# A change to a kernel

A Trainium2 kernel in raw Bass for eight cores. Each change is traced through the code before it is run; then its result is given, and at the end why.

## The inputs

From the reference program:

~~~python
D_MODEL = 1024
BATCH = 8
SEQ = 2048
DEPTH = 1
DEC_BATCH = 128
DEC_SEQ = 8
PAST_LEN = 16384
N_MEM = 256
GLA_HEADS = 4
GLA_DK = D_MODEL // 2 // GLA_HEADS
GLA_DV = D_MODEL // GLA_HEADS
GLA_QK = GLA_HEADS * GLA_DK
GLA_V = GLA_HEADS * GLA_DV
GLA_GATE_RANK = 16
GLA_TAU = 16.0
RET_HEADS = 4
RET_DK = D_MODEL // 2 // RET_HEADS
RET_DV = D_MODEL // RET_HEADS
RET_QK = RET_HEADS * RET_DK
RET_V = RET_HEADS * RET_DV
XA_HEADS = 4
XA_DH = D_MODEL // XA_HEADS
D_FF = 4 * D_MODEL
CHUNK = 64
ROPE_BASE = 10000.0
EPS = 1e-6
IN_WIDTHS = (GLA_QK, GLA_QK, GLA_V, GLA_V, GLA_GATE_RANK, RET_QK, RET_QK, RET_V, RET_V, D_MODEL, D_MODEL)
N_IN = 2 * GLA_QK + 2 * GLA_V + GLA_GATE_RANK + 2 * RET_QK + 2 * RET_V + 2 * D_MODEL
def setup_inputs(seed: int = 0) -> dict:
    key = jax.random.key(seed)
    ks = jax.random.split(key, 32)
    f32 = jnp.float32
    def w(k, shape, fan_in):
        return jax.random.normal(k, shape, f32) * (fan_in ** -0.5)
    def gain(k, shape):
        return 1.0 + 0.01 * jax.random.normal(k, shape, f32)
    return {
        "x_prompt": jax.random.normal(ks[0], (BATCH, SEQ, D_MODEL), f32),
        "x_sample": jax.random.normal(ks[1], (DEC_BATCH, DEC_SEQ, D_MODEL), f32),
        "state_gla": 0.1 * jax.random.normal(ks[2], (DEPTH, DEC_BATCH, GLA_HEADS, GLA_DK, GLA_DV), f32),
        "state_ret": 0.1 * jax.random.normal(ks[3], (DEPTH, DEC_BATCH, RET_HEADS, RET_DK, RET_DV), f32),
        "cache_mem_k": jax.random.normal(ks[4], (DEPTH, DEC_BATCH, N_MEM, XA_HEADS, XA_DH), f32),
        "cache_mem_v": jax.random.normal(ks[5], (DEPTH, DEC_BATCH, N_MEM, XA_HEADS, XA_DH), f32),
        "mem_prompt": jax.random.normal(ks[6], (BATCH, N_MEM, D_MODEL), f32),
        "w_in": w(ks[7], (DEPTH, D_MODEL, N_IN), D_MODEL),
        "w_gla_a2": w(ks[8], (DEPTH, GLA_GATE_RANK, GLA_QK), GLA_GATE_RANK),
        "b_gla_a": 0.01 * jax.random.normal(ks[9], (DEPTH, GLA_QK), f32),
        "g_gla_head": gain(ks[10], (DEPTH, GLA_HEADS, GLA_DV)),
        "g_ret_head": gain(ks[11], (DEPTH, RET_HEADS, RET_DV)),
        "w_mix_out": w(ks[12], (DEPTH, D_MODEL, D_MODEL), D_MODEL),
        "w_xq": w(ks[13], (DEPTH, D_MODEL, D_MODEL), D_MODEL),
        "w_xk": w(ks[14], (DEPTH, D_MODEL, D_MODEL), D_MODEL),
        "w_xv": w(ks[15], (DEPTH, D_MODEL, D_MODEL), D_MODEL),
        "w_xo": w(ks[16], (DEPTH, D_MODEL, D_MODEL), D_MODEL),
        "g_mem": gain(ks[17], (DEPTH, D_MODEL)),
        "w_up": w(ks[18], (DEPTH, D_MODEL, D_FF), D_MODEL),
        "w_down": w(ks[19], (DEPTH, D_FF, D_MODEL), D_FF),
        "g_pre_mix": gain(ks[20], (DEPTH, D_MODEL)),
        "g_post_mix": gain(ks[21], (DEPTH, D_MODEL)),
        "g_pre_xa": gain(ks[22], (DEPTH, D_MODEL)),
        "g_post_xa": gain(ks[23], (DEPTH, D_MODEL)),
        "g_pre_ffn": gain(ks[24], (DEPTH, D_MODEL)),
        "g_post_ffn": gain(ks[25], (DEPTH, D_MODEL)),
    }
~~~

## The kernel

This version passes the check below. Parts that the changes do not touch are left out, as marked.

~~~python
import numpy as np
from contextlib import ExitStack
import concourse.bass as bass
import concourse.mybir as mybir
from concourse.bass_utils import run_bass_kernel_spmd
F32 = mybir.dt.float32
BF16 = mybir.dt.bfloat16
AF = mybir.ActivationFunctionType
ALU = mybir.AluOpType
AX = mybir.AxisListType
D = 1024
EPS = 1e-6
# ... lines 13 to 46 left out
    def up(self, *key):
        self.n += 1
        self.at[key] = self.n
        return self.sem, 1
# ... lines 51 to 109 left out
def emit(nc, consts, known, book):
# ... lines 111 to 163 left out
    with ExitStack() as ph:
# ... lines 165 to 193 left out
        m.T = [ms([128, 512], F32) for _ in range(2)]
# ... lines 195 to 246 left out
        t2.p = [ms([128, 4, 256], BF16) for _ in range(2)]
        t2.KV += [ms([128, 2, D], BF16) for _ in range(NKV - 4)]
        t2.tmp = [ms([128, D], F32) for _ in range(2)]
        t2.xn = [ms([128, D], BF16) for _ in range(5)]
        t2.hf = [ms([128, 8, 128], BF16) for _ in range(2)]
        t2.gpost["g_post_xa"] = ms([128, D], F32)
        t2.mx = ms([128, 12], F32)
        t2.sm = ms([128, 12], F32)
        t2.rc = ms([128, 12], F32)
        t2.Zq = [ms([128, 8, 128], BF16) for _ in range(NZ)]
        t2.qTs = ms([128, 8, 128], BF16)
        t2.ps = ms([128, 4, 256], BF16)
        t2.pTs = ms([128, 8, 128], BF16)
        t2.junk = ms([128, D], BF16)
    t3 = Mem()
    with ExitStack() as ph:
        def ms(shape, dt):
            return sb(shape, dt, ph)
        UP0 = ms([128, 3, 8, 512], BF16)
        t3.hT = ms([128, 4, 8, 128], BF16)
        t3.DN = [ms([128, 4, D], BF16) for _ in range(5)]
        t3.uT = ms([128, 32, 512], BF16)
        t3.sq = [ms([128, 512], BF16) for _ in range(2)]
        t3.DN += [ms([128, 4, D], BF16) for _ in range(2)]
        t3.x = [ms([128, D], F32) for _ in range(3)]
        t3.tmp = [ms([128, D], F32) for _ in range(2)]
        t3.g = ms([128, D], F32)
        t3.junk = ms([128, D], BF16)
    def w_up_piece(f):
        if f < 3:
            return UP0[:, f, :, :]
        s, o = ((2, f - 3), (0, f - 5), (1, 0))[(f - 3) // 2]
        return W[:, s, 4 * o:4 * o + 4, :].rearrange("p k n -> p (k n)").rearrange("p (k n) -> p k n", n=512)
    def w_dn_piece(f):
        if f == 0:
            return W[:, 1, 4:8, :]
        return t3.DN[f - 1][:]
    phase = Phases(sig)
    ld_c = sig("ld_const"); ld_gp = sig("ld_premixrow"); ld_cb = sig("ld_constbf"); ld_x = [sig("ld_x%d" % i) for i in range(3)]
    ld_w = [sig("ld_wslot%d" % i) for i in range(3)]; ld_gain = {a: sig("ld_gain" + a) for a in "GR"}
    ld_S = [sig("ld_state%d" % q) for q in range(4)]; st_S = [sig("st_state%d" % q) for q in range(4)]
    st_m = [sig("st_merged%d" % i) for i in range(3)]; st_kv = [sig("st_memkv%d" % i) for i in range(2)]
    st_fin = {a: sig("st_finalstate" + a) for a in "GR"}
    p_nT = sig("p_normT"); p_c = sig("p_proj"); p_T = sig("p_qkT"); p_S = sig("p_scores")
    p_U = sig("p_update"); p_o = sig("p_out")
    a_sq = sig("a_sumsq"); a_gal = sig("a_gal"); a_z = sig("a_expz"); a_ln = sig("a_softplus")
    a_eb = sig("a_expcum"); a_gx = sig("a_expdecay"); a_T = sig("a_tanh"); a_v = sig("a_v")
    a_Sb = sig("a_statecast"); a_ss = sig("a_headsumsq"); a_fin = sig("a_finalstate")
    a_mk = sig("a_memkv"); a_hT = sig("a_hT"); a_qkT = sig("a_retqkT")
    d_0 = sig("d_init"); d_xn = sig("d_xn"); d_hT = sig("d_hT"); d_sc = sig("d_scan"); d_q = sig("d_q")
    d_k = sig("d_k"); d_rot = sig("d_rotparts"); d_T = sig("d_qkT"); d_AT = sig("d_AT"); d_P = sig("d_state")
    d_u = sig("d_gateprod"); d_w = sig("d_gate"); d_bn = sig("d_bnstats"); d_mA = sig("d_glaout")
    d_Zk = sig("d_maskedkeys"); d_on = sig("d_retout"); d_m = sig("d_merged")
    g_0 = sig("g_init"); g_rs = sig("g_rstd"); g_b = sig("g_midcum"); g_rot = sig("g_rot"); g_G = sig("g_gain")
    g_t = sig("g_step")
    ld_t = sig("ld_tailconst"); ld_m = [sig("ld_merged%d" % i) for i in range(3)]; ld_r = [sig("ld_resid%d" % i) for i in range(8)]
    st_x = [sig("st_resid%d" % i) for i in range(8)]; st_h = [sig("st_ffnin%d" % i) for i in range(2)]
    ld_kv = [sig("ld_kv%d" % i) for i in range(NKV)]; ld_xs = sig("ld_samplex"); st_xs = sig("st_samplex"); ld_v = sig("ld_promptv"); ld_up = [sig("ld_up%d" % i) for i in range(8)]
    ld_dn = [sig("ld_dn%d" % i) for i in range(8)]; ld_h = sig("ld_ffnin"); ld_x2 = [sig("ld_x2_%d" % i) for i in range(3)]
    st_y = [sig("st_y%d" % i) for i in range(3)]
    p_tr = sig("p_transposes"); p_mm = sig("p_tileout"); p_xq = sig("p_xq"); p_sc = sig("p_xscore"); p_pv = sig("p_xov")
    p_up = sig("p_up"); p_dn = sig("p_down")
    a_2 = sig("a_post"); a_xq = sig("a_xq"); a_ex = sig("a_xexp"); a_pv = sig("a_xov"); a_kT = sig("a_kT"); a_up = sig("a_square"); a_xn = sig("a_xn")
    d_2 = sig("d_post"); d_tr = sig("d_transposed"); d_xq = sig("d_xq"); d_mx = sig("d_max"); d_p = sig("d_probs"); d_pv = sig("d_xov")
    d_up = sig("d_up")
    g_2 = sig("g_rstd2"); g_x = sig("g_resid"); g_z = sig("g_maskq")
    def hT_done(n):
        return a_hT(n) if n % 2 else d_hT(n)
    def pl(c):
        return PLACE[c] % 4
    def drained(c):
        t = c[0]
        if t == "gal":
            return a_gal(c[1])
        if t == "z":
            return a_z(c[1], c[2])
        if t == "q":
            return d_q(c[1])
        if t == "k":
            return d_k(c[1])
# ... lines 327 to 333 stand in the diff
    def load_index(u):
        return 2 * u[0] + (u[1] == "R")
    def wslot(n):
        return W[:, n % 3, :, :]
    def is_core(u):
        return u is not None and u[1] in "GR"
    def before(u, kinds="GR"):
        i = UNITS.index(u) - 1
        while i >= 0 and UNITS[i][1] not in kinds:
            i -= 1
        return UNITS[i] if i >= 0 else None
    def before_same(u):
        i = UNITS.index(u) - 1
        while i >= 0 and not (UNITS[i][1] == u[1] and (UNITS[i][2] < 4) == (u[2] < 4)):
            i -= 1
        return UNITS[i] if i >= 0 else None
    def out_read(u, hf):
        if u[2] == 4:
            return d_on(u, 0) if u[1] == "R" else d_mA(u, 0)
        return d_on(u, 2 * hf + 1) if u[1] == "R" else d_mA(u, 2 * hf + 1)
    def state_read(u, hf):
        if u[2] == 4:
            return d_P(u, 13 if hf == 0 else 15)
        return d_P(u, 2 * hf + 1)
    SAMPLES = [u for u in UNITS if u[2] == 4]
    def gal_rows(j, n=17):
        p0 = 32 * (j % 4)
        return m.galT[p0:p0 + n, :]
    def gal_of(j, n):
        return gal_rows(j, n)[:, 0:512] if j < 4 else gal_rows(j, n)[:, 512:640]
    TILES = [(b, i) for b in range(5) for i in range(ntile(b))]
    ST = (4, 0)
    MORD = [ST] + TILES[:16]
    FORD = TILES[:15] + [ST, (3, 3)]
    SEQ_K = [(0, 1, 2), (3, 4, 5), (6, 7), ()]
    SEQ_V = [[(0, 1, 2), (3, 4, 5), (6, 7), ()], [(8, 9, 10), (11, 12, 13), (14, 15), ()]]
    def k_seqs(b, i):
        return [8 * b + j for j in SEQ_K[i]] if b < 2 else []
    def v_seqs(b, i):
        return SEQ_V[b - 2][i] if b >= 2 else ()
    def tn(t):
        return 4 * t[0] + t[1]
    def pe_chunk(pe, c):
        n = PLACE[c]
        b = n % 4
        if n >= 4:
            pe.wait_ge(*drained(CHUNKS[n - 4]))
        t = c[0]
        if t == "gal":
            c0, nt = BLK[c[1]]
            for k in range(8):
                mm = pe.matmul(out=bank(b)[0:16, 0:nt], lhsT=m.wga[:, k, :], rhs=m.hT[:, k, c0:c0 + nt], start=(k == 0), stop=(k == 7))
        elif t == "z":
            c0, nt = BLK[c[2]]
            h = c[1]
            mm = pe.matmul(out=bank(b)[:, 0:nt], lhsT=gal_rows(c[2])[:, 640 + h * 128:640 + (h + 1) * 128], rhs=gal_of(c[2], 17), start=True, stop=True)
        elif t == "mk":
            sl = wslot(8)
            for k in range(8):
                mm = pe.matmul(out=bank(b), lhsT=m.memT[:, k, c[2] * 128:(c[2] + 1) * 128], rhs=sl[:, k, c[3] * 512:(c[3] + 1) * 512], start=(k == 0), stop=(k == 7))
        else:
            u = c[1]
            sl = wslot(load_index(u))
            c0, nt = BLK[u[2]]
            def tok(i, off, w0, w):
                for k in range(8):
                    mm = pe.matmul(out=bank(b)[:, off:off + w], lhsT=m.hT[:, k, c0 + i * 128:c0 + (i + 1) * 128], rhs=sl[:, k, w0:w0 + w], start=(k == 0), stop=(k == 7))
                return mm
            def feat(off, w0):
                for k in range(8):
                    mm = pe.matmul(out=bank(b)[:, off:off + nt], lhsT=sl[:, k, w0:w0 + 128], rhs=m.hT[:, k, c0:c0 + nt], start=(k == 0), stop=(k == 7))
                return mm
            if t == "q":
                mm = feat(0, 0)
            elif t == "k":
                mm = feat(0, 128)
            elif t == "qk" and u[1] == "G":
                feat(0, 0)
                mm = feat(128, 128)
            elif t == "qk":
# ... lines 414 to 589 left out
    def expz(act, h, j):
# ... lines 591 to 594 left out
        act.activation(out=m.E[:, c0:c0 + nt], in_=bank(pl(("z", h, j)))[:, 0:nt], func=AF.Exp, scale=-1.0).then_inc(*a_z.up(h, j))
# ... lines 596 to 598 left out
    def decays(act, h):
# ... lines 600 to 603 left out
        act.activation(out=m.gx[:], in_=m.mg[:], func=AF.Exp, scale=-1.0 / 16).then_inc(*a_gx.up(h))
    def expcum(act, u):
        h, a, b = u
        c0, nt = BLK[b]
        act.wait_ge(*g_b(h, b))
        i = UNITS.index(u)
        prev = [v for v in UNITS[:i] if v[1] == "G"]
        if prev:
            act.wait_ge(*d_k(prev[-1], "kd") if prev[-1][2] == 4 else d_k(prev[-1]))
        if b == 0 and h:
            act.wait_ge(*a_fin(h - 1))
        act.activation(out=m.eb[:, 0:nt], in_=m.E[:, c0:c0 + nt], func=AF.Exp, scale=-1.0 / 16).then_inc(*a_eb.up(u, 0))
        if b == 4 and h:
            act.wait_ge(*d_P((h - 1, "G", 4), 15))
        act.activation(out=m.enb[:, 0:nt], in_=m.E[:, c0:c0 + nt], func=AF.Exp, scale=1.0 / 16).then_inc(*a_eb.up(u, 1))
        if b == 4:
            act.activation(out=m.s_ex[:], in_=m.s_rem[:], func=AF.Exp, scale=-1.0 / 16).then_inc(*a_eb.up(u, 2))
            act.activation(out=m.s_el[:], in_=m.E[:, c0:c0 + nt].rearrange("p (j c) -> p j c", c=8)[:, :, 7], func=AF.Exp, scale=-1.0 / 16).then_inc(*a_eb.up(u, 3))
    def act_period(act, u, w):
        def cast(i):
            h, a, b = w
            act.wait_ge(*d_P(w, i - 1))
            prev = before_same(w)
            if prev is not None:
                act.wait_ge(*p_o(prev, 1))
            sc = m.gx[:, 4 * b + i:4 * b + i + 1] if a == "G" else GAMMA[h] ** 128
            act.activation(out=m.Sb[a][:, i, :], in_=m.P[a][:], func=AF.Copy, scale=sc).then_inc(*a_Sb.up(w, i))
        def cast_next():
            h, a, b = w
            act.wait_ge(*d_P(w, 3))
            if b < 3:
                if not (h == 0 and b == 0):
                    act.wait_ge(*p_o(w, 0))
                sc = m.gx[:, 4 * b + 4:4 * b + 5] if a == "G" else GAMMA[h] ** 128
                act.activation(out=m.Sb[a][:, 0, :], in_=m.P[a][:], func=AF.Copy, scale=sc).then_inc(*a_Sb.up((h, a, b + 1), 0))
            elif a == "G":
                if h:
                    act.wait_ge(*st_fin["G"](h - 1))
                act.activation(out=m.fin[:], in_=m.P["G"][:], func=AF.Copy, scale=m.eb[:, 511:512]).then_inc(*a_fin.up(h))
        def sumsq(hf):
            act.wait_ge(*p_o(w, hf))
            prev = before_same(w)
            for i in (2 * hf, 2 * hf + 1):
                if prev is not None:
                    act.wait_ge(*g_rs(prev, hf))
                own_sq(w, i)
                act.activation(out=m.junk[:], in_=bank(6 + hf)[:, (i % 2) * 256:(i % 2) * 256 + 256], func=AF.Square, accum_out=ss[:, 20 + i:21 + i]).then_inc(*a_ss.up(w, i))
        def own_sq(v, i):
            n = SQS.index((v, i))
            if n:
                act.wait_ge(*a_ss(*SQS[n - 1]))
        def qkT():
            prev = before_same(w)
            act.wait_ge(*p_T(w))
            if prev is not None:
                act.wait_ge(*p_o(prev, 1))
            act.activation(out=m.qkT[:].rearrange("p i c -> p (i c)"), in_=bank16(4), func=AF.Copy).then_inc(*a_qkT.up(w))
        def cast_states(q):
            h, a, b = w
            act.wait_ge(*ld_S[q](w))
            i = SAMPLES.index(w)
            if q >= 2:
                act.wait_ge(*p_o(w, q - 2))
            elif i:
                act.wait_ge(*p_o(SAMPLES[i - 1], q + 2))
            act.activation(out=m.SB[q % 2][:], in_=m.S[q][:], func=AF.Copy, scale=1.0 if a == "G" else GAMMA[h] ** 8).then_inc(*a_Sb.up(w, q))
        def sumsq_s():
            prev = before_same(w)
            act.wait_ge(*p_o(w, 3))
            if prev is not None:
                act.wait_ge(*g_rs(prev, 0))
            own_sq(w, 0)
            act.activation(out=m.junk[:], in_=bank(6)[:, 0:256], func=AF.Square, accum_out=ss[:, 24:25]).then_inc(*a_ss.up(w, 0))
        def chunk(c):
            b = bank(pl(c))
            t = c[0]
            if t in ("q", "k", "qk"):
                return
            if t == "z":
                expz(act, c[1], c[2])
                return
            act.wait_ge(*p_c(*c))
            if t == "rA":
# ... lines 687 to 693 stand in the diff
                if prev is not None:
                    act.wait_ge(*p_o(prev, hf if u[2] < 4 else 3))
                    act.wait_ge(*p_U(prev, hf if u[2] < 4 else 7))
                kind = "s" if u[2] == 4 else "p"
                dst = m.s_v[:] if u[2] == 4 else m.v[u[1]][:, 2 * hf:2 * hf + 2, :].rearrange("p i v -> p (i v)")
                sc = 1.0 if u[1] == "G" else m.vsc[kind][:, u[0]:u[0] + 1]
                act.activation(out=dst, in_=b[:, 0:256] if u[2] == 4 else b, func=AF.Copy, scale=sc).then_inc(*a_v.up(u, hf))
            else:
                j = (2 * c[2] + c[3]) % 2
                if c[2]:
                    act.wait_ge(*st_kv[c[3]](c[1], 0))
                else:
                    act.wait_ge(*(a_eb((3, "G", 1), 1) if c[1] == "MK" else st_kv[c[3]]("MK", 1)))
                act.activation(out=m.kf[j], in_=b, func=AF.Copy).then_inc(*a_mk.up(*c[1:]))
        mine = []
        if w is not None and w[2] < 4:
            if w[1] == "R":
                qkT()
                mine = [lambda: cast(1), lambda: cast(2), lambda: cast(3), cast_next]
            else:
                mine = [lambda: cast(1), lambda: cast(2), lambda: cast(3), cast_next, lambda: sumsq(0), lambda: None, lambda: sumsq(1)]
        elif w is not None:
            cast_states(0)
            cast_states(1)
            mine = [lambda: cast_states(2), lambda: cast_states(3)]
            if w[1] == "G":
                mine += [lambda: None, lambda: None, lambda: None, lambda: None, sumsq_s]
        if u is not None:
            if u[1:] == ("R", 0) and u[0]:
                expcum(act, (u[0], "G", 4))
            if u[1] == "R" and u[2] in (1, 2):
                expcum(act, (u[0], "G", u[2] + 1))
            if u[1] == "R" and u[2] == 3 and u[0] < 3:
                softplus(act, u[0] + 1)
            for c in _chunks_of(u):
                chunk(c)
                if mine and c[0] in ("rA", "v", "mk"):
                    mine.pop(0)()
        while mine:
            mine.pop(0)()
        if u is not None:
            if u == FIRST:
                decays(act, 0)
                expcum(act, (0, "G", 0))
            if u == (0, "G", 0):
                expcum(act, (0, "G", 4))
            if u[1:] == ("G", 4):
                expcum(act, (u[0], "G", 1))
            if u[1:] == ("R", 3) and u[0] < 3:
                decays(act, u[0] + 1)
                expcum(act, (u[0] + 1, "G", 0))
    SQS = [(v, i) for v in UNITS if v[1] == "G" for i in range(ntile(v[2]))]
    tanh_order = [c[1:] for c in CHUNKS if c[0] == "rA"]
    def tanh_index(c):
        return tanh_order.index(c[1:])
    def dve_mixer(dve):
        dve.memset(m.galT[:, 0:640], 1.0).then_inc(*d_0.up("galT"))
        dve.memset(m.Zq[:], 0.0).then_inc(*d_0.up("Zq"))
        dve.wait_ge(*ld_gp("all"))
        for n in range(19):
            t = n
            if n == 17:
                dve.wait_ge(*ld_c("all"))
            dve.wait_ge(*g_rs("mix", n))
            if n >= 2:
                dve.wait_ge(*p_nT(n - 2))
            gain = m.gmem if t >= 17 else m.gpre[:]
            dve.scalar_tensor_tensor(out=m.xn[n % 2][:], in0=m.x[n % 3][:], scalar=rs[:, n:n + 1], in1=gain, op0=ALU.mult, op1=ALU.mult).then_inc(*d_xn.up(t))
            if n and (n - 1) % 2 == 0:
                hT_copy(dve, n - 1)
        hT_copy(dve, 18)
        for n, u in enumerate(UNITS):
            w = UNITS[n - 1] if n and is_core(UNITS[n - 1]) else None
            dve_period(dve, u, w)
        dve_period(dve, None, UNITS[-1])
    def hT_copy(eng, n):
        eng.wait_ge(*p_nT(n))
        dst = m.hT[:, :, n * 128:(n + 1) * 128] if n < 17 else m.memT[:, :, (n - 17) * 128:(n - 16) * 128]
        src = bank16(4 + n % 4).rearrange("p (k t) -> p k t", k=8)
        if n % 2:
            eng.activation(out=dst, in_=src, func=AF.Copy).then_inc(*a_hT.up(n))
        else:
            eng.tensor_copy(out=dst, in_=src).then_inc(*d_hT.up(n))
    def scans(dve, h, ts=range(17)):
        dve.wait_ge(*a_ln(h))
        for t in ts:
            x = m.E[:, t * 128:(t + 1) * 128]
            dve.tensor_tensor_scan(out=x, data0=m.first["p" if t < 16 else "s"][:], data1=x, initial=0.0, op0=ALU.mult, op1=ALU.add).then_inc(*d_sc.up(h, t))
    def dve_period(dve, u, w):
        h = u[0] if u is not None else None
        def zq():
            return bass.AP(m.Zq, 0, [[NSB * 128, 128], [128 + 8, NSB], [1, 8]])
        def seq(ap):
            return ap.rearrange("p (j c) -> p j c", j=NSB)
        def chunk_q(c):
            b = bank(pl(c))
            dve.wait_ge(*p_c(*c))
            prev = before_same(u)
            if c[0] == "q":
                dve.wait_ge(*a_eb(u, 0))
                if prev is not None:
                    dve.wait_ge(*p_o(prev, 1))
                dve.scalar_tensor_tensor(out=m.qe[:], in0=b, scalar=128.0 ** -0.5, in1=m.eb[:], op0=ALU.mult, op1=ALU.mult).then_inc(*d_q.up(u))
            elif c[0] == "k":
                dve.wait_ge(*a_eb(u, 1))
                dve.tensor_tensor(out=m.ke[:], in0=b, in1=m.enb[:], op=ALU.mult).then_inc(*d_k.up(u))
            elif u[1] == "G":
                dve.wait_ge(*a_eb(u, 2))
                i = SAMPLES.index(u)
                dve.wait_ge(*(p_o(SAMPLES[i - 1], 3) if i else d_0("Zq")))
                dve.scalar_tensor_tensor(out=zq(), in0=seq(b[:, 0:128]), scalar=128.0 ** -0.5, in1=seq(m.eb[:, 0:128]), op0=ALU.mult, op1=ALU.mult).then_inc(*d_q.up(u))
                dve.tensor_tensor(out=m.s_ke[:], in0=b[:, 128:256], in1=m.enb[:, 0:128], op=ALU.mult).then_inc(*d_k.up(u))
                dve.tensor_tensor(out=m.s_kd[:], in0=b[:, 128:256], in1=m.s_ex[:], op=ALU.mult).then_inc(*d_k.up(u, "kd"))
            else:
                hf = c[2]
                n = 2 if u[2] < 4 else 1
                t0 = 4 * u[2] + 2 * hf
                z = b[:, 0:256 * n].rearrange("p (i r d) -> p i r d", i=n, r=4)
                rots = rot_order.index((u, hf))
                if rots:
                    dve.wait_ge(*g_rot(*rot_order[rots - 1]))
                for j, (dst, tab) in enumerate(((m.ra, m.cos), (m.rb, m.sin))):
                    dve.tensor_tensor(out=dst[:, 0:n, :].rearrange("p i (r d) -> p i r d", r=4), in0=z,
                                      in1=tab[:, t0:t0 + n, :].unsqueeze(2).to_broadcast([128, n, 4, 64]), op=ALU.mult).then_inc(*d_rot.up(u, hf, j))
        def gate(c):
            i = c[2]
# ... lines 820 to 832 stand in the diff
                dve.wait_ge(*p_T(w))
                if prev is not None:
                    dve.wait_ge(*p_U(prev, 1))
                dve.tensor_copy(out=m.kT[:], in_=bank16(4)[:, 0:512]).then_inc(*d_T.up(w))
            elif w[1] == "G":
                dve.wait_ge(*p_T(w))
                masked_keys(bank16(4)[:, 0:128])
            elif w[2] == 4:
                dve.wait_ge(*p_T(w))
                dve.wait_ge(*p_o(SAMPLES[SAMPLES.index(w) - 1], 3))
                dve.tensor_copy(out=zq(), in_=seq(bank16(4)[:, 0:128])).then_inc(*d_T.up(w, "q"))
                dve.tensor_copy(out=m.s_kT[:], in_=bank16(4)[:, 128:256]).then_inc(*d_T.up(w, "k"))
                masked_keys(m.s_qk[:, 128:256])
        def masked_keys(src):
            i = SAMPLES.index(w)
            if i:
                dve.wait_ge(*p_U(SAMPLES[i - 1], 7))
            dve.tensor_tensor(out=m.Zk[:], in0=src.unsqueeze(1).to_broadcast([128, 4, 128]),
                              in1=m.ind4[:].unsqueeze(2).to_broadcast([128, 4, 128]), op=ALU.mult).then_inc(*d_Zk.up(w))
        def mask():
            prev = before_same(w)
            bk = bank(5)
            dve.wait_ge(*p_S(w))
            if w[2] == 4:
                if SAMPLES.index(w):
                    dve.wait_ge(*p_o(SAMPLES[SAMPLES.index(w) - 1], 3))
                dve.tensor_tensor(out=m.s_AT[:], in0=bk[:, 0:128], in1=m.caus["s"][:], op=ALU.mult).then_inc(*d_AT.up(w))
            else:
                if prev is not None:
                    dve.wait_ge(*p_o(prev, 1))
                dve.tensor_tensor(out=m.AT[w[1]][:], in0=bk.rearrange("p (i t) -> p i t", i=4),
                                  in1=m.caus["p"][:].unsqueeze(1).to_broadcast([128, 4, 128]), op=ALU.mult).then_inc(*d_AT.up(w))
        def state(hf):
            hw, a, b = w
            dve.wait_ge(*p_U(w, hf))
            for i in (2 * hf, 2 * hf + 1):
                U = bank(4 + hf)[:, (i % 2) * 256:(i % 2) * 256 + 256]
                P = m.P[a][:]
                if i:
                    dve.wait_ge(*a_Sb(w, i))
                    dve.wait_ge(*d_P(w, i - 1))
                if b == 0 and i == 0:
                    if hw:
                        dve.wait_ge(*(a_fin(hw - 1) if a == "G" else st_fin["R"](hw - 1)))
                    dve.tensor_copy(out=P, in_=U).then_inc(*d_P.up(w, i))
                else:
                    if i == 0:
                        dve.wait_ge(*a_Sb(w, 0))
                    sc = m.gx[:, 4 * b + i:4 * b + i + 1] if a == "G" else GAMMA[hw] ** 128
                    dve.scalar_tensor_tensor(out=P, in0=P, scalar=sc, in1=U, op0=ALU.mult, op1=ALU.add).then_inc(*d_P.up(w, i))
        def states_s(p):
            hw, a, b = w
            q = p // 2
            dve.wait_ge(*a_Sb(w, q))
            dve.wait_ge(*p_U(w, p))
            for j in (2 * p, 2 * p + 1):
                U = bank(4 + p % 2)[:, (j % 2) * 256:(j % 2) * 256 + 256]
                S = m.S[q][:, j % 4, :]
                sc = m.s_el[:, j:j + 1] if a == "G" else GAMMA[hw] ** 8
                dve.scalar_tensor_tensor(out=S, in0=S, scalar=sc, in1=U, op0=ALU.mult, op1=ALU.add).then_inc(*d_P.up(w, j))
        def stats(hf):
            hw, a, b = w
            prev = before_same(w)
            dve.wait_ge(*p_o(w, hf if b < 4 else 3))
            tiles = (2 * hf, 2 * hf + 1) if b < 4 else (0,)
            for i in tiles:
                po = bank(6 + hf)[:, (i % 2) * 256:(i % 2) * 256 + 256]
                x = m.bn[:, i, :] if b < 4 else m.s_bn[:]
                if prev is not None:
                    dve.wait_ge(*g_rs(prev, hf))
                dve.bn_stats(out=x[:, 0:6], in_=po).then_inc(*d_bn.up(w, i, 0))
            for i in tiles:
                x = m.bn[:, i, :] if b < 4 else m.s_bn[:]
                dve.wait_ge(*d_bn(w, i, 0))
                dve.bn_aggr(out=x[:, 6:8], in_=x[:, 0:6]).then_inc(*d_bn.up(w, i, 1))
            dve.wait_ge(*g_G(w, hf))
            for i in tiles:
                po = bank(6 + hf)[:, (i % 2) * 256:(i % 2) * 256 + 256]
                dst, G, x = (m.on[:, i, :], m.G["R"][:, i, :], m.bn[:, i, :]) if b < 4 else (m.s_on[:], m.s_G["R"][:], m.s_bn[:])
                dve.wait_ge(*d_bn(w, i, 1))
                dve.scalar_tensor_tensor(out=dst, in0=po, scalar=x[:, 6:7], in1=G, op0=ALU.subtract, op1=ALU.mult).then_inc(*d_on.up(w, i))
        def merge(w, hf):
# ... lines 915 to 919 left out
            for i in ((2 * hf, 2 * hf + 1) if b < 4 else (0,)):
                dst, on, mA, c = (m.mg16[:, i, :], m.on[:, i, :], m.mA[:, i, :], 28 + i) if b < 4 else (m.s_mg16[:], m.s_on[:], m.s_mA[:], 36)
                dve.wait_ge(*d_on(w, i))
                dve.wait_ge(*d_mA((hw, "G", b), i))
                dve.scalar_tensor_tensor(out=dst, in0=on, scalar=rs[:, c:c + 1], in1=mA, op0=ALU.mult, op1=ALU.add).then_inc(*d_m.up(w, i))
        def gla_out(hf):
# ... lines 926 to 929 left out
            for i in tiles:
                po = bank(6 + hf)[:, (i % 2) * 256:(i % 2) * 256 + 256]
                dst, G, c = (m.mA[:, i, :], m.G["G"][:, i, :], 20 + i) if b < 4 else (m.s_mA[:], m.s_G["G"][:], 24)
                dve.scalar_tensor_tensor(out=dst, in0=po, scalar=rs[:, c:c + 1], in1=G, op0=ALU.mult, op1=ALU.mult).then_inc(*d_mA.up(w, i))
# ... lines 934 to 1007 left out
    def rstd(pool, src, dst, scale, eps, done, key):
        n = src.shape[1]
        pool.tensor_scalar(out=src, in0=src, scalar1=scale, scalar2=eps, op0=ALU.mult, op1=ALU.add).then_inc(*g_t.up("var", *key))
        pool.wait_ge(*g_t("var", *key))
        pool.tensor_tensor(out=dst, in0=src, in1=half[:, 0:n], op=ALU.pow).then_inc(*done)
    def midcum(pool, h):
# ... lines 1014 to 1022 left out
        pool.tensor_tensor(out=m.mg[:, 1:16], in0=m.mg[:, 1:16], in1=Ep[:, 0:15, 127], op=ALU.add).then_inc(*g_b.up(h, "mg"))
# ... lines 1024 to 1035 left out
    def pool_period(pool, u, w):
        def rot(hf):
# ... lines 1038 to 1049 left out
            pool.tensor_tensor(out=q[:, :, :, 1, :], in0=B[:, :, 0], in1=A[:, :, 1], op=ALU.add).then_inc(*g_rot.up(u, hf))
        def gain(hf):
            h, a, b = u
            pool.wait_ge(*ld_gain[a](h))
            pool.wait_ge(*d_w(u, 2 * hf + 1 if b < 4 else 0))
            if b < 4:
                G = m.G[a][:, 2 * hf:2 * hf + 2, :]
                pool.tensor_tensor(out=G, in0=G, in1=m.gain[a][:].unsqueeze(1).to_broadcast([128, 2, 256]), op=ALU.mult).then_inc(*g_G.up(u, hf))
            else:
                G = m.s_G[a][:]
                pool.tensor_tensor(out=G, in0=G, in1=m.gain[a][:], op=ALU.mult).then_inc(*g_G.up(u, hf))
        def head_rstd(hf):
# ... lines 1062 to 1070 left out
            else:
# ... lines 1072 to 1078 left out
                pool.tensor_scalar(out=ss[:, r0:r0 + n], in0=x[:, :, 7], scalar1=16.0, scalar2=m.epsr[kind][:, h:h + 1], op0=ALU.mult, op1=ALU.add).then_inc(*g_t.up("var", w, hf))
# ... lines 1080 to 1108 left out
    def sp_mixer(sp):
# ... lines 1110 to 1112 left out
        def c(dst, src):
            sp.dma_start(out=dst, in_=src).then_inc(*ld_c.dma("all"))
# ... lines 1115 to 1470 left out
    def act_tail(act):
# ... lines 1472 to 1487 left out
        def xn(kind, t):
# ... lines 1489 to 1493 left out
            act.activation(out=t2.xn[k % 5][:], in_=xbuf(t)[:], func=AF.Copy, scale=rs[:, c:c + 1]).then_inc(*a_xn.up(kind, *t))
        def xq(b, c):
# ... lines 1496 to 1498 left out
            act.activation(out=t2.qT[:, c, :], in_=bank(4 + c % 2), func=AF.Copy, scale=1.0 / 16).then_inc(*a_xq.up(b, c))
# ... lines 1500 to 1517 left out
        def kt(j):
            dst = t2.KT if j < 0 else t2.KTs[j % 2]
# ... lines 1520 to 1522 left out
            act.activation(out=dst[:, 0:4, :].rearrange("p c m -> p (c m)"), in_=bank16(6 + TR_AT[("k", j, 0)] % 2), func=AF.Copy).then_inc(*a_kT.up(j))
# ... lines 1524 to 1538 left out
        act.activation(out=t2.qTs[:, 0:4, :], in_=bank(4).rearrange("p (c t) -> p c t", c=4), func=AF.Copy, scale=1.0 / 16).then_inc(*a_xq.up(4, 0))
# ... lines 1540 to 1601 left out
    def dve_tail(dve):
        def post(kind, t):
# ... lines 1604 to 1612 left out
            dve.scalar_tensor_tensor(out=t2.tmp[n % 2][:], in0=PSD[n % 2][:], scalar=rs[:, c:c + 1], in1=t2.gpost[gname][:], op0=ALU.mult, op1=ALU.mult).then_inc(*d_2.up("post", POST[kind], *t))
        def norm_t(kind, t):
# ... lines 1615 to 1618 left out
            if kind == "h":
                if i == 0 and 0 < b < 4:
                    dve.wait_ge(*p_xq(b - 1, 7))
                dst = t2.pT[:, :, 0:128] if t == ST else t2.hT[:, :, i * 128:(i + 1) * 128]
                gname = "g_pre_xa"
            else:
# ... lines 1625 to 1627 left out
                dst = t2.hf[n % 2][:]
                gname = "g_pre_ffn"
            dve.tensor_tensor(out=dst, in0=src, in1=gcol[gname][:].unsqueeze(2).to_broadcast([128, 8, 128]), op=ALU.mult).then_inc(*d_tr.up(*k))
# ... lines 1631 to 1653 left out
        def probs(b, i):
# ... lines 1655 to 1662 left out
            for h in range(4):
                dve.tensor_scalar(out=p[:, h, :], in0=p[:, h, :], scalar1=t2.rc[:, c0 + h:c0 + h + 1], scalar2=None, op0=ALU.mult).then_inc(*d_p.up(b, i, h))
        def probs_t(b, i):
# ... lines 1666 to 1669 left out
            dst = t2.pTs[:] if b == 4 else t2.pT[:, :, i * 128:(i + 1) * 128]
            dve.tensor_copy(out=dst, in_=bank16(6 + TR_AT[k] % 2).rearrange("p (c t) -> p c t", c=8)).then_inc(*d_tr.up(*k))
        def kt(j):
            dst = t2.KT if j < 0 else t2.KTs[j % 2]
# ... lines 1674 to 1676 left out
            dve.tensor_copy(out=dst[:, 4:8, :].rearrange("p c m -> p (c m)"), in_=bank16(6 + TR_AT[("k", j, 1)] % 2)).then_inc(*d_tr.up("k", j, 1))
# ... lines 1678 to 1693 left out
        dve.tensor_scalar(out=t2.qTs[:, 4:8, :], in0=bank(5).rearrange("p (c t) -> p c t", c=4), scalar1=1.0 / 16, scalar2=None, op0=ALU.mult).then_inc(*d_xq.up(4, 1))
        for t in (t1, t2_, t3_):
            norm_t("h", t)
        for b in range(4):
            for c in range(1, 8, 2):
# ... lines 1699 to 1701 left out
                dve.tensor_scalar(out=t2.qT[:, c, :], in0=bank(4 + c % 2), scalar1=1.0 / 16, scalar2=None, op0=ALU.mult).then_inc(*d_xq.up(b, c))
# ... lines 1703 to 1753 left out
    def pool_tail(pool):
# ... lines 1755 to 1760 left out
        def add(kind, t):
# ... lines 1762 to 1766 left out
            pool.tensor_tensor(out=x, in0=x, in1=t2.tmp[n % 2][:], op=ALU.add).then_inc(*g_x.up(kind, *t))
        def tiles(kind, ts, after):
            rstd_of("out", kind, ts[0])
            for n, t in enumerate(ts):
                add(kind, t)
# ... lines 1772 to 1822 left out
    FB = [(0, 4), (4, 4), (8, 3), (11, 3), (14, 3)]
    FS = [4 * p + r for p in (3, 4, 5, 6, 0, 1, 2, 7) for r in range(4)]
    def load_h(sp, b):
        if b:
            sp.wait_ge(*p_up(b - 1, FS[31]))
        n0, T = FB[b]
        for i in range(T):
# ... lines 1830 to 1839 left out
    def up_pe(pe, b, r):
        n0, T = FB[b]
# ... lines 1842 to 1847 left out
        for k in range(8):
            mm = pe.matmul(out=bank(up_bank(b, r))[:, 0:128 * T].rearrange("p (i t) -> p i t", i=T), lhsT=w[:, k, (f % 4) * 128:(f % 4) * 128 + 128],
                           rhs=t3.hT[:, 0:T, k, :], start=(k == 0), stop=(k == 7))
        mm.then_inc(*p_up.up(b, f))
    def up_act(act, b, r):
        n0, T = FB[b]
# ... lines 1854 to 1859 left out
        act.activation(out=t3.sq[r % 2][:, 0:128 * T], in_=bank(up_bank(b, r))[:, 0:128 * T], func=AF.Square).then_inc(*a_up.up(b, f))
    def up_dve(dve, b, r):
        n0, T = FB[b]
# ... lines 1863 to 1866 left out
        dve.scalar_tensor_tensor(out=t3.uT[:, f, 0:128 * T], in0=bank(up_bank(b, r))[:, 0:128 * T], scalar=0.0, in1=t3.sq[r % 2][:, 0:128 * T],
                                 op0=ALU.is_gt, op1=ALU.mult).then_inc(*d_up.up(b, f))
# ... lines 1869 to 1906 left out
    def pe_ffn(pe):
# ... lines 1908 to 1910 left out
        for b in range(5):
            n0, T = FB[b]
            nt = 128 * T
# ... lines 1914 to 1929 left out
            for i in range(2 if b == 0 else 0, T):
# ... lines 1931 to 1940 left out
    def act_ffn(act):
        n = 0
        for b in range(5):
            n0, T = FB[b]
            nt = 128 * T
            for r in range(EARLY if b == 0 else 0, 32):
                up_act(act, b, r)
            for i in range(T):
# ... lines 1949 to 1953 left out
    def dve_ffn(dve):
        n = 0
        dve.wait_ge(*ld_t("ffn"))
        for b in range(5):
            n0, T = FB[b]
            nt = 128 * T
            for r in range(EARLY if b == 0 else 0, 32):
                up_dve(dve, b, r)
            for i in range(T):
# ... lines 1963 to 1965 left out
                dve.scalar_tensor_tensor(out=t3.tmp[n % 2][:], in0=PSD[2 + n % 2][:], scalar=rs[:, n:n + 1], in1=t3.g[:], op0=ALU.mult, op1=ALU.mult).then_inc(*d_2.up("ffn", n))
                n += 1
    def pool_ffn(pool):
# ... lines 1969 to 1971 left out
        for n in range(17):
# ... lines 1973 to 1976 left out
            pool.tensor_tensor(out=t3.x[n % 3][:], in0=t3.x[n % 3][:], in1=t3.tmp[n % 2][:], op=ALU.add).then_inc(*g_x.up("ffn", n))
    def sp_ffn(sp):
# ... lines 1979 to 1989 left out
        for b in range(5):
            if b < 4:
                load_h(sp, b + 1)
            n0, T = FB[b]
            for n in range(n0, n0 + T):
# ... lines 1995 to 2036 left out
def kernel(x_prompt, x_sample, state_gla, state_ret, cache_mem_k, cache_mem_v, mem_prompt,
# ... lines 2038 to 2063 left out
    shared = {
# ... lines 2065 to 2069 left out
        "g_post_mix": f(g_post_mix)[0].reshape(1, D), "g_pre_xa": np.ascontiguousarray(f(g_pre_xa)[0].reshape(8, 128).T),
        "g_post_xa": f(g_post_xa)[0].reshape(1, D), "g_pre_ffn": np.ascontiguousarray(f(g_pre_ffn)[0].reshape(8, 128).T),
# ... lines 2072 to 2087 left out
    R = res.results
# ... lines 2089 to 2098 left out
~~~

## The check

Each version is built for the chip and then run in the instruction-level simulator with its race detector on. The run must end, and the outputs must be finite and agree with the reference within bounds. A version can fail by a data race, a semaphore race, a deadlock, NaN or inf, wrong values, a read of memory that it has not written, or a refusal by the build. The simulator fills memory that was never written with NaN and refuses most reads of bytes that still belong to an earlier tile. The race detector takes semaphore waits and drains, with what follows from them, as order. Queue order serves between TensorE's matmuls and transposes, except in the row-tile case below; on another engine it does not order a compute instruction's write after an earlier compute instruction's read, whatever the distance. It also counts as data races, when nothing orders them, two engines on one PSUM bank and 32-partition quadrant, reads included; two matmuls from different row tiles of one tiling mode into one bank and quadrant; and two Pool instructions in which different Q7 cores both read or both write the same 16 partitions, the cores being counted from each operand's start partition. A wait on an engine's compute instruction covers its earlier compute instructions. Most reads of SBUF or PSUM bytes last written under another tensor's name are refused, padding included.

## Change 1, to the kernel above

~~~diff
--- before.py
+++ after.py
@@ -327,7 +327,7 @@
         if t == "qk":
             return d_rot(c[1], c[2], 1) if c[1][1] == "R" else d_k(c[1], "kd")
         if t == "rA":
-            return d_u(c[1], c[2])
+            return d_w(c[1], c[2])
         if t == "v":
             return a_v(c[1], c[2])
         return a_mk(*c[1:])
@@ -687,7 +687,8 @@
                 j = tanh_index(c)
                 if j >= 2:
                     act.wait_ge(*d_w(*tanh_order[j - 2]))
-                act.activation(out=m.T[j % 2][:], in_=b, func=AF.Tanh, scale=0.5).then_inc(*a_T.up(*c[1:]))
+                act.activation(out=m.T[j % 2][:, 0:256], in_=b[:, 0:256], func=AF.Tanh, scale=0.5).then_inc(*a_T.up(*c[1:], 0))
+                act.activation(out=b[:, 256:512], in_=b[:, 256:512], func=AF.Tanh, scale=0.5).then_inc(*a_T.up(*c[1:], 1))
             elif t == "v":
                 hf = c[2]
                 prev = before_same(u)
@@ -820,13 +821,13 @@
             b = bank(pl(c))
             j = tanh_index(c)
             dst = m.s_G[u[1]][:] if u[2] == 4 else m.G[u[1]][:, i, :]
-            dve.wait_ge(*a_T(u, i))
+            dve.wait_ge(*a_T(u, i, 1))
             prev = before_same(u)
             if prev is not None:
                 dve.wait_ge(*(d_on(prev, i) if u[1] == "R" else d_mA(prev, i)))
             dve.scalar_tensor_tensor(out=dst, in0=m.T[j % 2][:, 0:256], scalar=1.0, in1=b[:, 0:256], op0=ALU.add, op1=ALU.mult).then_inc(*d_u.up(u, i))
             dve.wait_ge(*d_u(u, i))
-            dve.scalar_tensor_tensor(out=dst, in0=m.T[j % 2][:, 256:512], scalar=1.0, in1=dst, op0=ALU.add, op1=ALU.mult).then_inc(*d_w.up(u, i))
+            dve.scalar_tensor_tensor(out=dst, in0=b[:, 256:512], scalar=1.0, in1=dst, op0=ALU.add, op1=ALU.mult).then_inc(*d_w.up(u, i))
         def turn():
             prev = before_same(w)
             if w[1] == "G" and w[2] < 4:
~~~

### Trace

1. The diff by hunk.
 - `drained`: for `"rA"` the signal changes from `d_u` to `d_w`, same key `(u, i)`.
 - ACT `chunk`: one 512-wide tanh into `m.T[j % 2]` becomes two. Columns 0:256 go to `m.T`, and columns 256:512 are written back into PSUM bank `pl(c)`. Keys become `a_T(u, i, 0)` and `a_T(u, i, 1)`.
 - DVE `gate`: it waits on `a_T(u, i, 1)`, and the second `scalar_tensor_tensor` takes `b[:, 256:512]` instead of `m.T[...][:, 256:512]`.

2. Keys. For `c = ("rA", u, i)`, `a_T.up(*c[1:], 0)` records `(u, i, 0)` and the next line records `(u, i, 1)`. `up` adds one each time, so j=0 gives values 1 and 2, j=1 gives 3 and 4, and a middle j=60 gives 121 and 122. With 8 (head, kind) pairs of 16+1 tiles there are 136 chunks, so the last gives 271 and 272. Only ACT increments `a_T`, in program order. The gate waits for the even value, which covers the first tanh. No printed line still asks for the two-part key.

3. Legality. `out=b[:, 256:512]` is a ScalarE write to PSUM. The PSUM page of the Trainium skill permits 4-byte dtypes there. `bank(b)` is the fp32 matmul target, while 16-bit views have the separate name `bank16`, so the output is fp32. The second DVE operation has `in0` in PSUM and `in1=dst` in SBUF (`m.G` or `s_G`): one PSUM tensor input, within that page's limit of one. The first has `m.T` in SBUF and `b[:, 0:256]` in PSUM, unchanged.

4. Could the in-place tanh spoil a value needed later? The raw columns 256:512 were read only by the tanh in the printed code; the gate multiplies by raw `b[:, 0:256]`, which stays untouched. The new result is `(tanh_A + 1) * b[0:256]`, then `(tanh_B + 1) * dst`, as before. The tanh stays in fp32, so no rounding is added. For the sample unit i is 0 and the same two halves apply.

5. Is the bank refilled too early? DVE now reads it twice, the last read being the `d_w` instruction. PE at place n runs `pe.wait_ge(*drained(CHUNKS[n - 4]))`, which for an rA chunk is now `d_w(u, i)`. For rA at place 12 (bank 0), place 16 waits for the second read to complete. The same holds for any n by `n % 4`. With `d_u` that read would have been uncovered; the first hunk covers it.

6. Does ACT's new PSUM write meet another engine in that bank? Before it, ACT waits `p_c(*c)`, whose matmuls themselves followed the earlier chunk's drain, so older readers are behind it through PE. After it, DVE touches the bank only past `a_T(u, i, 1)`, that is after both tanhs. Banks 4 to 7 serve the other printed ACT and DVE work of the period, and chunks use `PLACE % 4`, banks 0 to 3. No pair is left unordered.

7. `m.T` reuse: for j=2 ACT waits `d_w(*tanh_order[0])`, which follows `d_u` of chunk 0, the only remaining reader of that buffer. Columns 256:512 are no longer written, and the printed reader of them is gone, so no NaN fill is read. For j=0 and 1 there is no earlier reader.

8. Accumulation bits: ACT's write does not change `has_written`. The next chunk's printed matmuls begin with `start=(k == 0)`, which overwrites, so tanh values do not leak into sums. The `"rA"` matmul call itself is left out, but `tok` sets `start` for each group.

9. Could the later drain form a cycle? `d_w` needs only `wait_ge(*d_u(u, i))` beyond what `d_u` needed, and DVE's next instruction supplies it. The wait on `d_on(prev, i)` or `d_mA(prev, i)` stood before `d_u` already. PE gains no dependency on later PE work. The handover of banks 0 to 3 to the tail is left out; the merged results printed need `d_w` through `g_G`.

10. Weighing: the riskiest access is DVE's second read, of `b[:, 256:512]`. It is closed on one side by `a_T(u, i, 1)` and on the other by `return d_w(c[1], c[2])`. No printed line leaves a fault, so the forecast is a pass, with the omitted tail handover and any hidden use of `a_T` as remaining doubt.

Verdict before the run: it passes the check (chance of passing: 90 in 100).

### Result

The version passed the check. It also gave the right result on a Trainium2 chip.

## Why change 1 passed

A near version failed with a data race:

~~~text
PsumBankConflict: PSUM bank conflict (core 0): DVE READ(ps0) and the earlier Activation WRITE(ps0) both use PSUM bank 0, partitions 0-31, and nothing orders them: the earlier instruction is Activation instruction #41 and engine DVE is only synchronized with Activation instructions through #40.
Prior Instruction I-13056 : ACT Activation out=[dt.float32@ps0_set+256:[[1024, 128], [1, 256]]] in=[dt.float32@ps0_set+256:[[1024, 128], [1, 256]], 0, 0.5, 0] func=ActivationFunctionType.Tanh  update:S[a_tanh]++1
[cut]
~~~

From that version to this one:

~~~diff
--- before.py
+++ after.py
@@ -822,5 +822,5 @@
             j = tanh_index(c)
             dst = m.s_G[u[1]][:] if u[2] == 4 else m.G[u[1]][:, i, :]
-            dve.wait_ge(*a_T(u, i, 0))
+            dve.wait_ge(*a_T(u, i, 1))
             prev = before_same(u)
             if prev is not None:
@@ -828,5 +828,4 @@
             dve.scalar_tensor_tensor(out=dst, in0=m.T[j % 2][:, 0:256], scalar=1.0, in1=b[:, 0:256], op0=ALU.add, op1=ALU.mult).then_inc(*d_u.up(u, i))
             dve.wait_ge(*d_u(u, i))
-            dve.wait_ge(*a_T(u, i, 1))
             dve.scalar_tensor_tensor(out=dst, in0=b[:, 256:512], scalar=1.0, in1=dst, op0=ALU.add, op1=ALU.mult).then_inc(*d_w.up(u, i))
         def turn():
~~~

DVE's first gate operation reads only `b[:, 0:256]`, but ACT's second tanh now writes `b[:, 256:512]` of the same bank. The columns are disjoint, yet the PSUM page of the Trainium skill, like the check, counts any two engines in one bank and quadrant as a conflict. So the DVE must wait for the second tanh before its first read. `dve.wait_ge(*a_T(u, i, 1))` stands ahead of both operations, and since a wait on an engine's compute instruction covers its earlier compute instructions, it covers the first tanh too.

The near version waited `a_T(u, i, 0)` there and placed `a_T(u, i, 1)` after the first operation. Its message fits: the ACT write is the Tanh on `ps0_set+256`, instruction #41, while DVE was synchronised through #40, likely the first tanh. The part of the message shown does not print the DVE instruction; it is the `d_u` operation, since the second one stood behind the later wait and the repair only moves that wait ahead of the first.

On the far side, `return d_w(c[1], c[2])` in `drained` keeps PE from refilling the bank before the second read. With `d_u` that read would be uncovered (not run).

The trace in hindsight. The forecast was right. Step 6 decided it: DVE touches the bank "only past `a_T(u, i, 1)`, that is after both tanhs", which is the order the near version lacked; step 5 closed the refill by PE. Recounted: 8 pairs of 17 tiles give 136 chunks and 272 increments, and j=60 gives 121 and 122. Step 10 ranked the second read as riskiest; the conflict that the near run met is on the first, closed by the same wait. Step 3 inferred fp32 from the names; the message prints `dt.float32` for the output. Steps 8 and 9 leaned on the omitted `"rA"` matmul call and tail handover; the pass, in the simulator and on a chip, settles those doubts for this version.

To carry over. When an engine starts writing part of a result back into a PSUM bank, check that every other engine's access to that bank and quadrant, even to other columns, is ordered before or after each such write, and that the refill waits for the last reader.
